# A change to a kernel

A Trainium2 kernel in Tile. Each change is traced through the code before it is run; then its result is given, and at the end why.

## The inputs

From the reference program:

~~~python
D_MODEL = 2048
BATCH = 1
SEQ = 128
DEPTH = 2
DEC_BATCH = 1
DEC_SEQ = 128
PAST_LEN = 128
GRID_W = 64
CHUNK = 128
QBLOCK = 128
A_WIDTH = 1024
A_GROUPS = 8
A_GDIM = A_WIDTH // A_GROUPS
NA_HEADS = 16
NA_HEAD_DIM = 64
NA_WIDTH = NA_HEADS * NA_HEAD_DIM
NA_KH_MAX = 8
NA_KW = 16
D_FF = 4 * D_MODEL
ROPE_THETA = 10000.0
EPS = 1e-6
N_MOD = 6
IN_COLS = 2 * A_WIDTH + 3 * NA_WIDTH + 2 * D_MODEL
SPLITS = [int(s) for s in np.cumsum([A_WIDTH, A_WIDTH, NA_WIDTH, NA_WIDTH, NA_WIDTH, D_MODEL])]
kernel_name = 'hybrid_gmlp_natten_prefix_diffusion_step'
_first_inputs = setup_inputs
_narrow_inputs = setup_inputs
~~~

The reference program's inputs, by name, type and shape:

~~~text
x_prompt: float32 [1, 128, 2048]
x_sample: float32 [1, 128, 2048]
cache_ctx_k: float32 [1, 2, 16, 128, 64]
cache_ctx_v: float32 [1, 2, 16, 128, 64]
c: float32 [1, 2048]
c_ctx: float32 [2048]
w_mod: float32 [2, 2048, 12288]
b_mod: float32 [2, 12288]
g_pre_mix: float32 [2, 2048]
g_post_mix: float32 [2, 2048]
g_pre_ffn: float32 [2, 2048]
g_post_ffn: float32 [2, 2048]
w_in: float32 [2, 2048, 9216]
sgu_ln_g: float32 [2, 1024]
sgu_ln_b: float32 [2, 1024]
sgu_w: float32 [2, 8, 128, 128]
sgu_b: float32 [2, 8, 128]
na_rpb: float32 [2, 16, 15, 31]
w_pa: float32 [2, 1024, 2048]
w_pb: float32 [2, 1024, 2048]
w_out: float32 [2, 2048, 2048]
w_ff1: float32 [2, 2048, 8192]
w_ff2: float32 [2, 8192, 2048]
~~~

## The kernel

This version passes the check below. Parts that the changes do not touch are left out, as marked.

~~~python
import numpy as np
import concourse.bass as bass
import concourse.tile as tile
from concourse import mybir
from concourse.masks import make_identity
F32 = mybir.dt.float32
BF16 = mybir.dt.bfloat16
F32R = mybir.dt.float32r
U8 = mybir.dt.uint8
AF = mybir.ActivationFunctionType
OP = mybir.AluOpType
AX = mybir.AxisListType
D = 2048
T = 256
DEPTH = 2
EPS = 1e-6
NEG = -3.0e38
RAW_BUFS = 6
MOD_BUFS = 4
SPLIT_BUFS = 4
HELD = 10
RAW_HELD = 3
BUFS = 42
S2_BUFS = 6
LEAD = 7
START_MODS = [2, 2, 2, 2, 4, 4, 0]
MOD_QUADS = []
for _l in range(DEPTH):
    for _ms in ((1, 0), (2,), (4, 3), (5,)):
        MOD_QUADS += [(_l, _m, _q) for _q in range(4) for _m in _ms]
BG_LIMIT = 5.0
MOD_LIMIT = [2.0, 2.0, 2.0, 2.0]
START_SPLIT = 3
FINE_MODS = [0, 4, 4, 0, 0, 0, 0]
ENDS = [20, 33, 44, 48]
PE_QUADS = set(range(11)) | {12, 14, 16, 18, 38, 42}
FIN_LAG = 4
MOD_AGE = 4
START_BUFS = 6
PACE = [0.6, 0.92, 0.92, 0.92]
S_START = 60
S_STEP = 4
MOD_ON_PE = [n in PE_QUADS for n in range(48)]
LAST = [11, 4, 11, 4]
CHAIN_AT = (0, 1, 3, 4, 6, 7, 9, 11, 12)
AHEAD = [0] * 9 + [1, 2, 3, 4, 5, 6] + [6] * 6 + [7, 8, 9]
SWAP16 = [i ^ 16 for i in range(32)]
class Job:
    __slots__ = ("src", "raw", "group", "kh", "parts", "mod", "fine", "after")
    def __init__(self, src, group=None, kh=0, mod=None, fine=False):
        self.src, self.group, self.kh, self.mod, self.fine = src, group, kh, mod, fine
        self.raw = self.parts = None
        self.after = 0
class Group:
    __slots__ = ("n", "tok", "rhs", "post", "ps", "part", "acc")
    def __init__(self, n, rhs, post, tok=False):
        self.n, self.rhs, self.post, self.tok = n, rhs, post, tok
        self.ps = self.acc = None
        self.part = False
def _metered(load, key, fn, fixed, per_k):
    def call(out, *a, **k):
        n = 1
        for d in out.shape[1:]:
            n *= d
        load[key] += fixed + per_k * n / 1000.0
        return fn(out, *a, **k)
    return call
class _Meter:
    def __init__(self, load, eng):
        self.load, self.eng = load, eng
    def __getattr__(self, name):
        fast = name in ("tensor_scalar", "tensor_copy")
        return _metered(self.load, "dve", getattr(self.eng, name), 0.08, 0.55 if fast else 1.05)
def body(tc, io):
    nc = tc.nc
    pools = [
        tc.tile_pool(name="const", bufs=1),
        tc.tile_pool(name="u4", bufs=BUFS),
        tc.tile_pool(name="s2", bufs=S2_BUFS),
        tc.tile_pool(name="tiny", bufs=16),
        tc.tile_pool(name="psm", bufs=2, space=bass.MemoryType.PSUM),
        tc.tile_pool(name="psa", bufs=4, space=bass.MemoryType.PSUM),
        tc.tile_pool(name="psd", bufs=1, space=bass.MemoryType.DRAM),
# ... lines 84 to 87 left out
    def u4(dt=F32, name="u4"):
        return u4p.tile([128, 1024], dt, tag="u4", name=name)
    def s2(dt=F32):
        return s2p.tile([128, 512], dt, tag="s2", name="s2")
    def tiny(n):
        return tinyp.tile([128, 16], F32, tag="tiny", name="tiny")[:, :n]
    def aux():
        return psa.tile([128, 512], F32, tag="aux", name="aux")
    def v4(t, n=4):
        return t.rearrange("p (b t) -> p b t", b=n)
    def f(t):
        return t.bitcast(F32)
    load = dict(dve=0.0, act=0.0)
    act = _metered(load, "act", nc.scalar.activation, 0.2, 0.83)
    dve = _Meter(load, nc.vector)
    tt = dve.tensor_tensor
    X = {}
    def load_x(src):
        for c in range(4):
            X[c] = v4(u4())
            nc.sync.dma_start(X[c], src[:, 4 * c:4 * c + 4, :])
    cT = cst.tile([128, 16, 2], F32, name="cT")
    nc.sync.dma_start(cT, io["cT"])
    bmod = cst.tile([128, DEPTH, 6, 16], F32, name="bmod")
    gv = cst.tile([128, DEPTH, 4, 16], F32, name="gv")
    nc.sync.dma_start(bmod, io["bmod"])
    nc.sync.dma_start(gv, io["gv"])
    ropec = cst.tile([128, 2, 128], F32, name="ropec")
    cmask = cst.tile([128, 128], U8, name="cmask")
    csw = cst.tile([128, 16, 32], F32, name="csw")
    dve.memset(csw, 0.0)
    act(csw[:, :, 0:2], cT, AF.Silu)
    sbc = cst.tile([128, 2, D], F32, name="sbc")
    c2 = sbc[:, 0, :32]
    nc.sync.dma_start(c2, io["c2"].rearrange("g (p f) -> (g p) f", f=32))
    act(c2, c2, AF.Silu)
    ident = cst.tile([128, 128], F32, name="ident")
    make_identity(nc, ident)
    ones = cst.tile([128, 128], F32, name="ones")
    dve.memset(ones, 1.0)
    epsb = cst.tile([128, 1], F32, name="epsb")
    dve.memset(epsb, EPS)
    neg = cst.tile([128, 1], F32, name="neg")
    dve.memset(neg, NEG)
    sd = psd.tile([2, D], F32, name="sd")
    mv = cst.tile([128, DEPTH, 6, 16, 2], F32, name="mv")
    junk = cst.tile([128, 1024], BF16, name="junk")
    dump = cst.tile([128, 512], BF16, name="dump")
    gd = psd.tile([DEPTH, 2, 2, D], F32, name="gd")
    ready = set()
    def mat(l, m, kt, g):
        assert (l, m, kt) in ready
        return mv[:, l, m, kt, g:g + 1]
    def derive(l, m, k0, nk):
        ready.update((l, m, k) for k in range(k0, k0 + nk))
        d = mv[:, l, m, k0:k0 + nk, :]
        if m in (1, 4):
            g = gv[:, l, 0 if m == 1 else 2, k0:k0 + nk]
            dve.scalar_tensor_tensor(d, d, 1.0, g[:, :, None].to_broadcast([128, nk, 2]), op0=OP.add, op1=OP.mult)
        elif m in (2, 5):
            g = gv[:, l, 1 if m == 2 else 3, k0:k0 + nk]
            tt(d, d, g[:, :, None].to_broadcast([128, nk, 2]), op=OP.mult)
    def mod_dot(job):
        l, m, q, k = job.mod
        if k == 0:
# ... lines 153 to 164 left out
    bg, bgm = [], []
    def pump(queue):
        if queue:
            try:
                next(queue[0])
            except StopIteration:
                queue.pop(0)
    def drain(queue):
        while queue:
            pump(queue)
    def mod_fin(l, m, k0, nb, accs_ps):
        accs = s2()[:, :128 * nb]
        act(accs, accs_ps[:, :128 * nb], AF.Copy)
        for _ in range(FIN_LAG):
# ... lines 179 to 187 left out
        tt(d, d, bm, op=OP.add)
        derive(l, m, k0, nb)
    def mod_mm(job):
        l, m, q, k = job.mod
        nk, k0, nb = (4, 4 * (k % 4), 2) if job.fine else (2, 2 * k, 4)
# ... lines 193 to 202 left out
    def mod_jobs(n):
        l, m, q = MOD_QUADS[n]
        return [Job(io["wm"][8 * n + k], mod=(l, m, q, k), fine=n < 2) for k in range(8)]
    def quad():
        return v4(u4(F32R)), v4(u4(F32R))
    def rms_cols(src):
        r = tiny(src.shape[1])
        act(r, src, AF.Sqrt, bias=epsb, scale=1.0 / D)
        dve.reciprocal(r, r)
        return r
    def spread(r):
        o = aux()
        for g in range(2):
            nc.tensor.transpose(o[:, 128 * g:128 * g + 128], r[:, g:g + 1].to_broadcast([128, 128]), ident)
        return o
    def fold(acc, sq, first):
        s = v4(sq)
        tt(s[:, 0:2, :], s[:, 0:2, :], s[:, 2:4, :], op=OP.add)
        if first:
            tt(acc, s[:, 0, :], s[:, 1, :], op=OP.add)
        else:
            tt(s[:, 0, :], s[:, 0, :], s[:, 1, :], op=OP.add)
            tt(acc, acc, s[:, 0, :], op=OP.add)
    def h_part(todo, tiles, r2, l, ma, mb, c, steps, flush):
        def finish():
            t, s = todo.pop(0)
            tt(low[:, s, :], t[:, s, :], f(high[:, s, :]), op=OP.subtract)
        t, (high, low) = tiles
        for b0, n in steps:
            s = slice(b0, b0 + n)
            if r2 is not None:
                tt(t[:, s, :], X[c][:, s, :], r2[:, None, :T].to_broadcast([128, n, T]), op=OP.mult)
            for b in range(b0, b0 + n):
                for g in range(2):
                    w = t[:, b, 128 * g:128 * g + 128]
                    sc, sh = mat(l, ma, 4 * c + b, g), mat(l, mb, 4 * c + b, g)
                    if g == 0 or n == 1:
                        dve.tensor_scalar(w, w, sc, sh, op0=OP.mult, op1=OP.add)
                    else:
                        act(w, w, AF.Identity, scale=sc, bias=sh)
            act(high[:, s, :], t[:, s, :], AF.Copy)
            todo.append((t, s))
            if len(todo) > 1:
                finish()
        while flush and todo:
            finish()
    def split(job):
        wh, wl = v4(u4(F32R, "wh"), 2), v4(u4(F32R, "wl"), 2)
        r = v4(job.raw, 2)
        act(wh, r, AF.Copy)
        tt(wl, r, f(wh), op=OP.subtract)
        job.parts = (wh, wl)
    def mm_half(job, gs=(0, 1)):
        G = job.group
        if G.ps is None:
            G.ps = psm.tile([128, 1024], F32, tag="mm", name="mm")
        wh, wl = job.parts
        n = (2 if job.kh < 2 else 4) if G.part else 2 * G.n
        for j in range(2):
            kt = 2 * job.kh + j
            hl = [h[:, kt % 4, :] for h in G.rhs[kt // 4]]
            first, last = kt % n == 0, kt % n == n - 1
            if G.tok:
                for g in gs:
                    o = G.ps[:, 512 * g:512 * g + 512]
                    hh, lo = (h[:, 128 * g:128 * g + 128] for h in hl)
                    nc.tensor.matmul(o, hh, wh[:, j, :], start=first, stop=False)
                    nc.tensor.matmul(o, hh, wl[:, j, :], start=False, stop=False)
                    nc.tensor.matmul(o, lo, wh[:, j, :], start=False, stop=last)
            else:
                hh, lo = hl
                for b in range(4):
                    o = G.ps[:, T * b:T * b + T]
                    s = slice(128 * b, 128 * b + 128)
                    kw = dict(skip_group_check=True)
                    nc.tensor.matmul(o, wh[:, j, s], hh, start=first and b % 2 == 0, stop=False, **kw)
                    nc.tensor.matmul(o, wh[:, j, s], lo, start=False, stop=False, **kw)
                    nc.tensor.matmul(o, wl[:, j, s], hh, start=False, stop=last, **kw)
    def gtiles(src, G):
        return [Job(src[k], G, k) for k in range(G.n)]
    def mixing(l, hs):
        S = {}
        st = S.setdefault
        pre, seq = [], []
        def open_layer():
            S["wsT"] = u4()
            nc.sync.dma_start(S["wsT"], io["wsT"][l])
            for n in ("lng", "lnb", "bs"):
                t = u4()
                nc.sync.dma_start(t, io[n][l:l + 1, :].to_broadcast([128, 1024]))
                S[n] = t
        def post_av(a):
            def post(ps, gs):
                if a == 0 and gs[0] == 0:
                    S["av"] = [u4(), u4()]
                for g in gs:
                    act(S["av"][g][:, 512 * a:512 * a + 512], ps[:, 512 * g:512 * g + 512], AF.Gelu_apprx_tanh)
            return post
        def post_au(a):
            def post(ps):
                t = u4()
                act(t, ps, AF.Gelu_apprx_tanh)
                st("u", []).append(t)
                if a == 0:
                    open_layer()
                else:
                    bg.append(sgu())
            return post
        def sgu():
# ... lines 312 to 322 left out
                dve.scalar_tensor_tensor(ag[:, 2:3], ag[:, 0:1], -1.0, ag[:, 3:4], op0=OP.mult, op1=OP.mult)
                yield
                act(a, a, AF.Identity, scale=ag[:, 3:4], bias=ag[:, 2:3])
                yield
                tt(a, a, S["lng"], op=OP.mult)
                yield
                tt(a, a, S["lnb"], op=OP.add)
                yield
            del S["lng"], S["lnb"]
            ws = v4(S["wsT"], 8)
            bs = v4(S["bs"], 8)
            ya = [quad() for _ in range(2)]
            for k in range(4):
                o = aux()
                for j in range(2):
                    for g in range(2):
                        gi = 2 * k + j
                        nc.tensor.matmul(o[:, T * j + 128 * g:T * j + 128 * g + 128],
                                         S["av"][g][:, 128 * gi:128 * gi + 128], ws[:, gi, :], start=True, stop=True)
                yield
                t = s2()
# ... lines 344 to 348 left out
                yield
                hi, lo = (h[:, 2 * (k % 2):2 * (k % 2) + 2, :] for h in ya[k // 2])
                act(hi, t, AF.Copy)
                yield
                tt(lo, t, f(hi), op=OP.subtract)
            for n in ("av", "u", "wsT", "bs"):
                del S[n]
            S["yav"] += ya
        S["yav"], S["ybv"], S["mg"] = [], [], 0
        def rope(ap):
            sh = v4(s2())
            dve.stream_shuffle(sh, ap, SWAP16)
            tt(ap, ap, ropec[:, 0:1, :].to_broadcast([128, 4, 128]), op=OP.mult)
            yield
            tt(sh, sh, ropec[:, 1:2, :].to_broadcast([128, 4, 128]), op=OP.mult)
            tt(ap, ap, sh, op=OP.add)
        def post_q(a):
            def post(ps):
                t = u4()
                act(t, ps, AF.Copy, scale=0.125)
                st("q", []).append(v4(t))
                bg.append(rope(v4(t)[:, :, 128:]))
            return post
        def post_k(a):
            def post(ps):
                p = v4(ps)
                if a == 0:
                    S["kp"] = u4()
                t = v4(u4())
                nc.sync.dma_start(t[:, :, 128:], io["ckT"][l][:, 4 * a:4 * a + 4, :])
                act(t[:, :, :128], p[:, :, 128:], AF.Copy)
                act(v4(S["kp"], 8)[:, 4 * a:4 * a + 4, :], p[:, :, :128], AF.Copy)
                st("kx", []).append(t)
                bg.append(rope(t[:, :, :128]))
                if a == 1:
                    nc.sync.dma_start(io["state_k"][l], S["kp"])
            return post
        def post_v(a):
            def post(ps, gs):
                if a == 0:
                    S["v"] = [u4(), u4()]
                    load_bias(0)
                    S["cv"] = u4()
                    nc.sync.dma_start(S["cv"], io["cv"][l])
                for g in range(2):
                    act(S["v"][g][:, 512 * a:512 * a + 512], ps[:, 512 * g:512 * g + 512], AF.Copy)
                if a == 1:
                    nc.sync.dma_start(io["state_v"][l], S["v"][0])
                    bg.append(attention())
            return post
        def load_bias(t):
            b = s2()
            nc.sync.dma_start(b, io["bias"][l, t])
            S["bias", t] = b
        def attention():
            yb = [quad() for _ in range(2)]
            for t in range(4):
# ... lines 406 to 417 left out
                P = u4()
                p4 = v4(P)
                for s, e in ((0, 0), (1, 1), (1, 0), (0, 1)):
# ... lines 421 to 423 left out
                    else:
                        act(p4[:, 2 * s:2 * s + 2, 128:], o[:, :, 128:], AF.Copy)
                if t < 3:
                    load_bias(t + 1)
                mx, sm = tiny(4), tiny(4)
                dve.tensor_reduce(mx, p4, axis=AX.X, op=OP.max, negate=True)
                yield
                for i in range(4):
                    act(p4[:, i, :], p4[:, i, :], AF.Exp, bias=mx[:, i:i + 1], scale=1.0, accum_out=sm[:, i:i + 1])
                yield
                dve.reciprocal(sm, sm)
                yield
                for i in range(4):
                    act(p4[:, i, :], p4[:, i, :], AF.Copy, scale=sm[:, i:i + 1])
                yield
                pw, pc = aux(), aux()
                for i in range(4):
                    nc.tensor.transpose(pw[:, 128 * i:128 * i + 128], p4[:, i, :128], ident)
                for i in range(4):
                    nc.tensor.transpose(pc[:, 128 * i:128 * i + 128], p4[:, i, 128:], ident)
                tw, tcx = s2(), s2()
                act(tw, pw, AF.Copy)
                act(tcx, pc, AF.Copy)
                yield
                yield
                o = aux()
                for b in range(2):
                    for e, (w, p) in enumerate(((S["v"][1], tw), (S["cv"], tcx))):
                        for s in range(2):
                            h, i = 2 * (2 * t + b) + s, 2 * s + b
                            nc.tensor.matmul(o[64 * s:64 * s + 64, 128 * b:128 * b + 128], w[:, 64 * h:64 * h + 64],
                                             p[:, 128 * i:128 * i + 128], start=e == 0, stop=e == 1)
                hi, lo = (h[:, 2 * (t % 2):2 * (t % 2) + 2, 128:] for h in yb[t // 2])
                act(hi, v4(o)[:, 0:2, :], AF.Copy)
                yield
                tt(lo, v4(o)[:, 0:2, :], f(hi), op=OP.subtract)
            for t in range(2):
                sc = [aux(), aux()]
                kp = v4(S["kp"], 8)
                for b in range(4):
# ... lines 464 to 468 left out
                P = u4()
# ... lines 470 to 508 left out
        def until(key):
            def go():
                while not S[key]:
                    pump(bg)
            return go
        def post_gate(key):
            def post(ps, gs):
                t = u4()
                act(t, ps, AF.Tanh, scale=0.5)
                S[key] = t
            return post
        def post_pa(j):
            def post(ps, gs):
                t = S.pop("sg")
                dve.scalar_tensor_tensor(t, t, 1.0, ps, op0=OP.add, op1=OP.mult)
                m[j] = t
            return post
        def post_pb(j):
            def post(ps, gs):
                t = S.pop("sg")
                dve.scalar_tensor_tensor(t, t, 1.0, ps, op0=OP.add, op1=OP.mult)
                bg.append(merge(t, m.pop(j)))
            return post
        def merge(t, ma):
            tt(t, t, ma, op=OP.add)
            yield
            yield
            for e in range(2):
                o = aux()
                for b in range(2):
                    for g in range(2):
                        c = 512 * g + 256 * e + 128 * b
                        nc.tensor.transpose(o[:, T * b + 128 * g:T * b + 128 * g + 128], t[:, c:c + 128], ident)
                if e == 0:
                    mg.append(quad())
                    out = mg[-1]
                hi, lo = (h[:, 2 * e:2 * e + 2, :] for h in out)
                act(hi, v4(o, 2), AF.Copy, scale=0.5)
                yield
                yield
                dve.scalar_tensor_tensor(lo, v4(o, 2), 0.5, f(hi), op0=OP.mult, op1=OP.subtract)
                S["mg"] += 1
        def merged(n):
            def go():
                while S["mg"] < n:
                    pump(bg)
            return go
        Y = new_out(l, 2)
        def post_out(o):
            def post(ps, gs):
                if o == 0:
                    load_rows(io["x"] if l == 0 else xd)
                out_stats(Y, ps, o, gs)
            return post
# ... lines 563 to 593 left out
    def new_out(l, m):
        return {"l": l, "m": m, "st": [tiny(4) for _ in range(2)]}
    def load_rows(src):
        for o in range(4):
            X[o] = v4(u4(), 2)
            nc.sync.dma_start(X[o], src[:, o])
    def load_gate(Y):
        def go():
            l, m = Y["l"], Y["m"]
            o = aux()
            nc.tensor.transpose(o[:32, :128], mv[:, l, m].rearrange("p k g -> p (k g)"), ident)
            t = s2()[:32, :128]
            act(t, o[:32, :128], AF.Copy)
            d = gd[l, m // 3]
            nc.sync.dma_start(d.rearrange("g (k p) -> k g p", p=128), t)
            Y["y"] = []
            for k in range(4):
                y = v4(u4(), 2)
                Y["y"].append(y)
                for g in range(2):
                    nc.sync.dma_start(y[:, g, :], d[g:g + 1, 512 * k:512 * k + 512].to_broadcast([128, 512]))
        return go
    def out_stats(Y, src, o, gs):
        src = v4(src, 2)
        for g in gs:
            act(dump, src[:, g, :], AF.Square, accum_out=Y["st"][g][:, o:o + 1])
        for g in gs[::-1]:
            y = Y["y"][o][:, g, :]
            tt(y, src[:, g, :], y, op=OP.mult)
    def ffn(l, hs):
        seq = []
        Y = new_out(l, 5)
        acc = []
        def post_ff1(hid):
            def post(ps):
                t = u4()
                act(t, ps, AF.Relu)
                act(t, t, AF.Square)
                hid.append(quad())
                hi, lo = hid[-1]
                act(hi, v4(t), AF.Copy)
                tt(lo, v4(t), f(hi), op=OP.subtract)
            return post
        def post_ff1_rows(hid):
            def turn(t, g):
                yield
                o = aux()
                for b in range(4):
                    nc.tensor.transpose(o[:, 128 * b:128 * b + 128], t[:, 128 * b:128 * b + 128], ident)
                hi, lo = (h[:, :, 128 * g:128 * g + 128] for h in hid[0])
                act(hi, v4(o), AF.Copy)
                yield
                tt(lo, v4(o), f(hi), op=OP.subtract)
            def post(ps, gs):
                for g in gs:
                    if g == 0:
                        hid.append(quad())
                    t = s2()
                    act(t, ps[:, 512 * g:512 * g + 512], AF.Relu)
                    act(t, t, AF.Square)
                    bg.append(turn(t, g))
            return post
        def post_ff2(c, o):
            def post(ps, gs):
                if c == 0:
                    acc.append(u4())
                    act(acc[o], ps, AF.Copy)
                elif c < 3:
                    tt(acc[o], acc[o], ps, op=OP.add)
                else:
                    for g in gs:
                        w = slice(512 * g, 512 * g + 512)
                        tt(acc[o][:, w], acc[o][:, w], ps[:, w], op=OP.add)
                    out_stats(Y, acc[o], o, gs)
            return post
        for c in range(4):
            hid = []
            for o in range(4):
                rows = c == o == 0
                seq.append(gtiles(io["f1"][l, 4 * c + o],
                                  Group(8, hs, (post_ff1_rows if rows else post_ff1)(hid), rows)))
            for o in range(4):
                seq.append(gtiles(io["f2"][l, o, 8 * c:8 * c + 8], Group(8, hid, post_ff2(c, o), True)))
        return seq, Y
    def chain(Y, hs, nxt, spill, g):
        def rms(st):
            s = tiny(1)
            dve.tensor_reduce(s, st, axis=AX.X, op=OP.add)
            return rms_cols(s)
        r = rms(Y["st"][g])
        yield
        st = tiny(4)
        for o in range(4):
            x = X[o][:, g, :]
            dve.scalar_tensor_tensor(x, Y["y"][o][:, g, :], r, x, op0=OP.mult, op1=OP.add)
            if nxt is None:
                nc.sync.dma_start(io["y"][:, o, g], x)
                continue
            act(dump, x, AF.Square, accum_out=st[:, o:o + 1])
            if spill is not None:
                nc.sync.dma_start(spill[:, o, g], x)
        if nxt is None:
            return
        yield
        r2 = rms(st)
        yield
        ln, ma, mb = nxt
        w = slice(128 * g, 128 * g + 128)
        xr = {}
        def scaled(o):
            if o < 4:
                xr[o] = s2()
                dve.tensor_scalar(xr[o], X[o][:, g, :], r2, None, op0=OP.mult)
        scaled(0)
        yield
        last = None
        for o in range(4):
            if g == 0:
                hs.append(quad())
            scaled(o + 1)
            ps = aux()
            x = xr.pop(o)
            for b in range(4):
                nc.tensor.transpose(ps[:, 128 * b:128 * b + 128], x[:, 128 * b:128 * b + 128], ident)
            if last is not None:
                tt(*last, op=OP.subtract)
            t, ps = v4(s2()), v4(ps)
            if o % 2 == 0:
                for m, src, op in ((ma, ps, OP.mult), (mb, t, OP.add)):
                    mat(ln, m, 4 * o, g), mat(ln, m, 4 * o + 3, g)
                    tt(t, src, mv[:, ln, m, 4 * o:4 * o + 4, g:g + 1].to_broadcast([128, 4, 128]), op=op)
            else:
                for b in range(4):
                    act(t[:, b, :], ps[:, b, :], AF.Identity, scale=mat(ln, ma, 4 * o + b, g),
                        bias=mat(ln, mb, 4 * o + b, g))
            hi, lo = (h[:, :, w] for h in hs[o])
            act(hi, t, AF.Copy)
            last = lo, t, f(hi)
            yield
        tt(*last, op=OP.subtract)
    modi = [0]
    items, loads, mloads, mods = [], [], [], []
    def take_quads(n):
        r = []
        for k in range(modi[0], modi[0] + n):
            r += [(j, MOD_ON_PE[k]) for j in mod_jobs(k)]
        modi[0] += n
        mods.extend(r)
        mloads.extend(j for j, _ in r)
        return r
    def lay(seq):
        for s in seq:
            if not isinstance(s, list):
                items.append(s)
                continue
            for j in s:
                items.append((j, (0, 1), True))
                loads.append(j)
    def lay_halves(jobs, nows=None):
        for g in range(2):
            for k, j in enumerate(jobs):
                if nows is not None:
                    items.append(nows(8 * g + k))
                items.append((j, (g,), g == 1))
        loads.extend(jobs)
    def to_end(n, halves, k):
        def go():
            P["end"] = 8 * n
            pace(halves, k)
        return go
    def pace(halves, k):
        P["t0"], P["m0"] = P["t"], P["md"]
        P["ml"] = MOD_LIMIT[k]
        P["rate"] = (P["end"] - P["md"]) / (halves * PACE[k])
    def need(n):
        def go():
            while P["md"] < 8 * n:
                advance()
                one_mod()
            drain(bgm)
        return go
    def held(on):
        def go():
            P["held"], P["cap"] = on, HELD if on else SPLIT_BUFS
        return go
    def ahead(p):
        P["cap"] = HELD - max(0, p if p < 8 else 8 if p < 16 else p - 8) + AHEAD[p]
    chains = [[], []]
    def step(g, n, *args):
        def go():
            if n == 0:
                chains[g].append(chain(*args, g))
            if n in CHAIN_AT and chains[g]:
                pump(chains[g])
        return go
    hs = [[] for _ in range(2 * DEPTH)]
    def start_rest():
        nc.sync.dma_start(ropec, io["rope"])
        start["m"] = u4()[:, :128]
        nc.sync.dma_start(start["m"], io["cmask"])
        nc.sync.dma_start(sd.rearrange("g (p f) -> (g p) f", f=32), c2)
    def start_mask():
        dve.tensor_copy(cmask, start["m"])
    start = {}
    def start_norm():
        acc = s2()[:, :T]
        for c in range(4):
            sq = u4()
            act(v4(sq), X[c], AF.Square)
            fold(acc, sq, c == 0)
        o = aux()
        for g in range(2):
            nc.tensor.matmul(o[:, 2 * g:2 * g + 2], acc[:, 128 * g:128 * g + 128], ones[:, 0:2], start=True, stop=True)
        act(acc, spread(rms_cols(o[:, 0:4:2]))[:, :T], AF.Copy)
        start["r2"] = acc
        scale_x(0)
    def scale_x(*cs):
        for c in cs:
            tt(X[c], X[c], start["r2"][:, None, :].to_broadcast([128, 4, T]), op=OP.mult)
    def start_h(c, steps=((0, 1), (1, 1), (2, 2))):
        def go():
            drain(bgm)
            if steps[0][0] == 0:
                start["t"] = X[c], quad()
                hs[0].append(start["t"][1])
            if P["cap"] == 0:
                P["cap"] = 1
                advance()
            h_part([], start["t"], None, 0, 1, 0, c, steps, True)
            P["cap"] = SPLIT_BUFS if c == 3 else START_SPLIT
        return go
    def load_s():
        P["free"] = True
        pace(8 * (18 + 4 + 4 - LEAD), 0)
    def spread_s(force=False):
        while P["s"] and (force or P["t"] >= P["s0"]):
            g, k = P["s"].pop(0)
            nc.sync.dma_start(sbc[:, g, k], sd[g:g + 1, k].to_broadcast([128, 1024]))
            P["s0"] += S_STEP
    seqs = [mixing(0, hs[0]), ffn(0, hs[1]), mixing(1, hs[2]), ffn(1, hs[3])]
    lead = seqs[0][0][:LEAD]
    for gt in lead:
        gt[0].group.part = True
    def more(i, n, nxt):
        items.append(n)
        mloads.extend(j for j, _ in nxt[:n])
        del nxt[:n]
    def lead_job(j):
        j.after = len(mloads)
        items.append((j, (0, 1), True))
        loads.append(j)
    first = take_quads(2)
    mods[:] = nxt = [first[8 * m + 4 * c + k] for c in range(2) for m in range(2) for k in range(4)]
    mloads[:] = [j for j, _ in nxt[:8]]
    nxt = nxt[8:]
    load_x(io["xT"])
    items += [4, start_norm, lambda: drain(bgm), 4, start_h(0, ((0, 1), (1, 1))), lambda: scale_x(1, 2, 3)]
    for i, gt in enumerate(lead):
        if i == LEAD - 1:
            items.append(start_h(0, ((2, 2),)))
        lead_job(gt[0])
        more(i, FINE_MODS[i], nxt)
    for q in range(4):
        for i, gt in enumerate(lead):
            if i == LEAD - 1 and q < 3:
                items.append(start_h(q + 1))
            for j in gt[2 * q:2 * q + 2] if q else gt[1:2]:
                lead_job(j)
            if i == 4 and q < 2:
                items.append(start_mask if q else start_rest)
            if q < 3:
                if i == 0:
                    nxt = take_quads(2)
                    del mloads[-16:]
                more(i, START_MODS[i], nxt)
    items.append(load_s)
    xd = psd.tile([128, 4, 2, 512], F32, name="xd")
    take_quads(len(MOD_QUADS) - 8)
    lay(seqs[0][0][LEAD:-LAST[0]])
    for i in range(1, 5):
        seq, Y = seqs[i - 1]
        items += [need((12, 24, 36, 48)[i - 1]), load_gate(Y)]
        lay(seq[-LAST[i - 1]:-1])
        items.insert(len(items) - 8, held(True))
        items.append(need(ENDS[i - 1]))
        args = (Y, hs[i], (i // 2, 1, 0) if i % 2 == 0 else (i // 2, 4, 3), xd if i == 2 else None) if i < 4 else (
            Y, None, None, None)
        def first(p, a=args):
            def go():
                if p >= 8:
                    step(0, p - 8, *a)()
                    ahead(p - 8)
            return go
        lay_halves(seq[-1], first)
        if i == 4:
            items += [step(1, p, *args) for p in range(2)]
            break
        def second(p, a=args):
            def go():
                step(0, p + 8, *a)()
                step(1, p, *a)()
                ahead(p + 8)
            return go
        lay_halves(seqs[i][0][0], second)
        items.append(held(False))
        items.append(to_end(ENDS[i], 8 * (24 if i == 2 else 30), i))
        lay(seqs[i][0][1:-LAST[i]])
    P = dict(held=False, nl=0, nm=0, ns=0, live=0, mlive=0, sp=0, cap=0, md=0, t=0, free=False, ml=0.0, t0=0, m0=0, rate=0.0, s0=S_START,
             s=[(g, slice(k, k + 1024)) for g in range(2) for k in (0, 1024)], end=8 * ENDS[0])
    def fetch(j, name):
        j.raw = u4(name=name)
        j.after = P["t"]
        nc.sync.dma_start(j.raw, j.src)
    def advance():
        while True:
            moved = False
            if P["nm"] < min(len(mloads), P["end"]) and P["mlive"] < MOD_BUFS + (START_BUFS if P["nm"] < 64 else 0):
                fetch(mloads[P["nm"]], "mraw")
                P["mlive"] += 1
                P["nm"] += 1
                moved = True
            if P["nl"] < len(loads) and P["live"] < (RAW_HELD if P["held"] else RAW_BUFS) and loads[P["nl"]].after <= P["nm"]:
                fetch(loads[P["nl"]], "raw")
                P["nl"] += 1
                P["live"] += 1
                moved = True
            if P["ns"] < P["nl"] and P["sp"] < P["cap"]:
                split(loads[P["ns"]])
                P["ns"] += 1
                P["sp"] += 1
                P["live"] -= 1
                moved = True
            if not moved:
                return
    def one_mod():
        j, on_pe = mods[P["md"]]
        if not on_pe:
            spread_s(True)
        (mod_mm if on_pe else mod_dot)(j)
        P["md"] += 1
        P["mlive"] -= 1
    def quota():
        return P["m0"] + P["rate"] * (P["t"] - P["t0"])
    def ease(n):
        for k in load:
            load[k] = max(0.0, load[k] - 2.62 * n)
    for it in items:
        if callable(it):
            if not P["free"]:
                advance()
            it()
        elif isinstance(it, int):
            for _ in range(it):
                advance()
                one_mod()
        else:
            advance()
            job, gs, last = it
            pump(bgm)
            if max(load.values()) < BG_LIMIT:
                pump(bg)
            mm_half(job, gs)
            P["sp"] -= last
            P["t"] += len(gs) / 2 if job.group.tok else 1
            spread_s()
            if P["free"] and P["md"] < min(P["nm"], P["end"], quota()) and P["t"] - mods[P["md"]][0].after >= MOD_AGE:
                if not mods[P["md"]][1]:
                    if load["dve"] < P["ml"]:
                        one_mod()
                elif P["md"] + 1 < P["nm"] and P["t"] - mods[P["md"] + 1][0].after >= MOD_AGE:
                    one_mod()
                    one_mod()
            ease(len(gs) / 2)
            G = job.group
            if G.part and job.kh in (0, 1, 3, 5, 7):
                if job.kh == 0:
                    G.acc = u4()
                    act(G.acc, G.ps, AF.Copy)
                else:
                    tt(G.acc, G.acc, G.ps, op=OP.add)
                G.ps = None
                if job.kh == 7:
                    G.post(*((G.acc, gs) if G.tok else (G.acc,)))
                    G.acc = None
            elif job.kh == G.n - 1:
                G.post(*((G.ps, gs) if G.tok else (G.ps,)))
                if last:
                    G.ps = None
    ms.__exit__(None, None, None)
    for p in reversed(pools):
        p.__exit__(None, None, None)
def _tiles(w):
    n, g = w.shape[-2] // 256, w.shape[-1] // 512
    w = w.reshape(w.shape[:-2] + (n, 2, 128, g, 512))
    w = np.moveaxis(w, -2, -5)
    w = np.swapaxes(w, -3, -2)
    return np.ascontiguousarray(w).reshape(w.shape[:-2] + (1024,))
def _layout(I):
    f32 = np.float32
    L = DEPTH
    A = {}
    xx = np.concatenate([I["x_prompt"][0], I["x_sample"][0]], axis=0)
    A["x"] = xx.reshape(2, 128, 4, 512).transpose(1, 2, 0, 3)
    A["xT"] = xx.T.reshape(16, 128, T).transpose(1, 0, 2)
    cc = np.stack([I["c_ctx"], I["c"][0]], axis=-1)
    A["cT"] = cc.reshape(16, 128, 2).transpose(1, 0, 2)
    A["bmod"] = I["b_mod"].reshape(L, 6, 16, 128).transpose(3, 0, 1, 2)
    A["gv"] = np.stack([I["g_pre_mix"], I["g_post_mix"], I["g_pre_ffn"], I["g_post_ffn"]], axis=1).reshape(
        L, 4, 16, 128).transpose(3, 0, 1, 2)
    A["wi"] = _tiles(I["w_in"])
# ... lines 1004 to 1006 left out
    A["f1"] = _tiles(I["w_ff1"])
    A["f2"] = _tiles(I["w_ff2"])
# ... lines 1009 to 1026 left out
    rows = np.arange(2)
# ... lines 1028 to 1033 left out
    A["cmask"] = np.tile(~ok, (2, 2)).astype(f32)
# ... lines 1035 to 1046 left out
def kernel(**inputs):
# ... lines 1048 to 1051 left out
    io = {}
    for n, a in arrays.items():
        io[n] = nc.dram_tensor(n, a.shape, mybir.dt.from_np(a.dtype), kind="ExternalInput").ap()
    for n, s in (("y", (128, 4, 2, 512)), ("state_k", (DEPTH, 128, 1024)), ("state_v", (DEPTH, 128, 1024))):
        io[n] = nc.dram_tensor(n, s, F32, kind="ExternalOutput").ap()
# ... lines 1057 to 1065 left out
~~~

## The check

Each version is built for the chip and then run in the instruction-level simulator with its race detector on. The run must end, and the outputs must be finite and agree with the reference within bounds. A version can fail by a data race, a semaphore race, a deadlock, NaN or inf, wrong values, a read of memory that it has not written, or a refusal by the build. The simulator fills memory that was never written with NaN and refuses most reads of bytes that still belong to an earlier tile. Tile gives a tile its slot at its first write; tiles of one tag take their slots in the order in which the code first writes them, while other ready work may be reordered; a deadlock over slots is found when the kernel is built.

## Change 1, to the kernel above

~~~diff
--- before.py
+++ after.py
@@ -18,8 +18,8 @@
 RAW_BUFS = 6
 MOD_BUFS = 4
 SPLIT_BUFS = 4
-HELD = 10
-RAW_HELD = 3
+HELD = 11
+RAW_HELD = 2
 BUFS = 42
 S2_BUFS = 6
 LEAD = 7
@@ -29,11 +29,11 @@
     for _ms in ((1, 0), (2,), (4, 3), (5,)):
         MOD_QUADS += [(_l, _m, _q) for _q in range(4) for _m in _ms]
 BG_LIMIT = 5.0
-MOD_LIMIT = [2.0, 2.0, 2.0, 2.0]
+MOD_LIMIT = [4.0, 2.0, 3.0, 2.0]
 START_SPLIT = 3
 FINE_MODS = [0, 4, 4, 0, 0, 0, 0]
-ENDS = [20, 33, 44, 48]
-PE_QUADS = set(range(11)) | {12, 14, 16, 18, 38, 42}
+ENDS = [20, 35, 44, 48]
+PE_QUADS = set(range(11)) | {14}
 FIN_LAG = 4
 MOD_AGE = 4
 START_BUFS = 6
@@ -41,9 +41,10 @@
 S_START = 60
 S_STEP = 4
 MOD_ON_PE = [n in PE_QUADS for n in range(48)]
-LAST = [11, 4, 11, 4]
-CHAIN_AT = (0, 1, 3, 4, 6, 7, 9, 11, 12)
-AHEAD = [0] * 9 + [1, 2, 3, 4, 5, 6] + [6] * 6 + [7, 8, 9]
+LAST = [11, 6, 11, 6]
+CHAIN_AT = (0, 1, 3, 3, 6, 7, 7.5, 9, 10.5, 11, 12.5), (0, 1.5, 3, 3, 6, 8, 8.5, 10, 10.5, 12, 12.5)
+AHEAD = [(0, 0)] * 5 + [(1, 0), (2, 1), (2, 2), (3, 2), (4, 2), (4, 3), (4, 3), (5, 4)] + [(5, 5)] * 3 + [
+    (6, 5), (6, 6), (7, 6), (7, 7), (8, 8), (9, 9), (9, 9), (9, 9)]
 SWAP16 = [i ^ 16 for i in range(32)]
 class Job:
     __slots__ = ("src", "raw", "group", "kh", "parts", "mod", "fine", "after")
@@ -106,12 +107,11 @@
         for c in range(4):
             X[c] = v4(u4())
             nc.sync.dma_start(X[c], src[:, 4 * c:4 * c + 4, :])
+    load_x(io["xT"])
     cT = cst.tile([128, 16, 2], F32, name="cT")
     nc.sync.dma_start(cT, io["cT"])
     bmod = cst.tile([128, DEPTH, 6, 16], F32, name="bmod")
     gv = cst.tile([128, DEPTH, 4, 16], F32, name="gv")
-    nc.sync.dma_start(bmod, io["bmod"])
-    nc.sync.dma_start(gv, io["gv"])
     ropec = cst.tile([128, 2, 128], F32, name="ropec")
     cmask = cst.tile([128, 128], U8, name="cmask")
     csw = cst.tile([128, 16, 32], F32, name="csw")
@@ -119,8 +119,6 @@
     act(csw[:, :, 0:2], cT, AF.Silu)
     sbc = cst.tile([128, 2, D], F32, name="sbc")
     c2 = sbc[:, 0, :32]
-    nc.sync.dma_start(c2, io["c2"].rearrange("g (p f) -> (g p) f", f=32))
-    act(c2, c2, AF.Silu)
     ident = cst.tile([128, 128], F32, name="ident")
     make_identity(nc, ident)
     ones = cst.tile([128, 128], F32, name="ones")
@@ -246,11 +244,14 @@
                 finish()
         while flush and todo:
             finish()
-    def split(job):
-        wh, wl = v4(u4(F32R, "wh"), 2), v4(u4(F32R, "wl"), 2)
-        r = v4(job.raw, 2)
-        act(wh, r, AF.Copy)
-        tt(wl, r, f(wh), op=OP.subtract)
+    def split_high(job):
+        wh = v4(u4(F32R, "wh"), 2)
+        act(wh, v4(job.raw, 2), AF.Copy)
+        job.parts = (wh,)
+    def split_low(job):
+        wh, = job.parts
+        wl = v4(u4(F32R, "wl"), 2)
+        tt(wl, v4(job.raw, 2), f(wh), op=OP.subtract)
         job.parts = (wh, wl)
     def mm_half(job, gs=(0, 1)):
         G = job.group
@@ -329,6 +330,8 @@
                 tt(a, a, S["lnb"], op=OP.add)
                 yield
             del S["lng"], S["lnb"]
+            yield
+            yield
             ws = v4(S["wsT"], 8)
             bs = v4(S["bs"], 8)
             ya = [quad() for _ in range(2)]
@@ -436,6 +439,7 @@
                 for i in range(4):
                     act(p4[:, i, :], p4[:, i, :], AF.Copy, scale=sm[:, i:i + 1])
                 yield
+                yield
                 pw, pc = aux(), aux()
                 for i in range(4):
                     nc.tensor.transpose(pw[:, 128 * i:128 * i + 128], p4[:, i, :128], ident)
@@ -531,6 +535,7 @@
             return post
         def merge(t, ma):
             tt(t, t, ma, op=OP.add)
+            yield
             yield
             yield
             for e in range(2):
@@ -623,27 +628,22 @@
     def ffn(l, hs):
         seq = []
         Y = new_out(l, 5)
-        acc = []
-        def post_ff1(hid):
-            def post(ps):
-                t = u4()
-                act(t, ps, AF.Relu)
-                act(t, t, AF.Square)
-                hid.append(quad())
-                hi, lo = hid[-1]
-                act(hi, v4(t), AF.Copy)
-                tt(lo, v4(t), f(hi), op=OP.subtract)
-            return post
-        def post_ff1_rows(hid):
+        acc, done = [], [0] * 4
+        def turned():
+            while min(done) < 2:
+                pump(bg)
+            done[:] = [0] * 4
+        def post_ff1(hid, o):
             def turn(t, g):
                 yield
-                o = aux()
+                ps = aux()
                 for b in range(4):
-                    nc.tensor.transpose(o[:, 128 * b:128 * b + 128], t[:, 128 * b:128 * b + 128], ident)
-                hi, lo = (h[:, :, 128 * g:128 * g + 128] for h in hid[0])
-                act(hi, v4(o), AF.Copy)
-                yield
-                tt(lo, v4(o), f(hi), op=OP.subtract)
+                    nc.tensor.transpose(ps[:, 128 * b:128 * b + 128], t[:, 128 * b:128 * b + 128], ident)
+                hi, lo = (h[:, :, 128 * g:128 * g + 128] for h in hid[o])
+                act(hi, v4(ps), AF.Copy)
+                yield
+                tt(lo, v4(ps), f(hi), op=OP.subtract)
+                done[o] += 1
             def post(ps, gs):
                 for g in gs:
                     if g == 0:
@@ -669,11 +669,10 @@
         for c in range(4):
             hid = []
             for o in range(4):
-                rows = c == o == 0
-                seq.append(gtiles(io["f1"][l, 4 * c + o],
-                                  Group(8, hs, (post_ff1_rows if rows else post_ff1)(hid), rows)))
+                seq.append(gtiles(io["f1"][l, 4 * c + o], Group(8, hs, post_ff1(hid, o), True)))
             for o in range(4):
-                seq.append(gtiles(io["f2"][l, o, 8 * c:8 * c + 8], Group(8, hid, post_ff2(c, o), True)))
+                jobs = gtiles(io["f2"][l, o, 8 * c:8 * c + 8], Group(8, hid, post_ff2(c, o), True))
+                seq += [jobs[:6], turned, jobs[6:]] if o == 0 else [jobs]
         return seq, Y
     def chain(Y, hs, nxt, spill, g):
         def rms(st):
@@ -706,19 +705,15 @@
                 dve.tensor_scalar(xr[o], X[o][:, g, :], r2, None, op0=OP.mult)
         scaled(0)
         yield
-        last = None
         for o in range(4):
             if g == 0:
                 hs.append(quad())
-            scaled(o + 1)
             ps = aux()
             x = xr.pop(o)
             for b in range(4):
                 nc.tensor.transpose(ps[:, 128 * b:128 * b + 128], x[:, 128 * b:128 * b + 128], ident)
-            if last is not None:
-                tt(*last, op=OP.subtract)
             t, ps = v4(s2()), v4(ps)
-            if o % 2 == 0:
+            if o == 0:
                 for m, src, op in ((ma, ps, OP.mult), (mb, t, OP.add)):
                     mat(ln, m, 4 * o, g), mat(ln, m, 4 * o + 3, g)
                     tt(t, src, mv[:, ln, m, 4 * o:4 * o + 4, g:g + 1].to_broadcast([128, 4, 128]), op=op)
@@ -728,9 +723,11 @@
                         bias=mat(ln, mb, 4 * o + b, g))
             hi, lo = (h[:, :, w] for h in hs[o])
             act(hi, t, AF.Copy)
-            last = lo, t, f(hi)
+            scaled(o + 1)
+            if o:
+                yield
+            tt(lo, t, f(hi), op=OP.subtract)
             yield
-        tt(*last, op=OP.subtract)
     modi = [0]
     items, loads, mloads, mods = [], [], [], []
     def take_quads(n):
@@ -774,20 +771,24 @@
         return go
     def held(on):
         def go():
-            P["held"], P["cap"] = on, HELD if on else SPLIT_BUFS
+            P["held"], P["cap"], P["low"] = on, HELD if on else SPLIT_BUFS, 99
         return go
     def ahead(p):
-        P["cap"] = HELD - max(0, p if p < 8 else 8 if p < 16 else p - 8) + AHEAD[p]
+        own = HELD - max(0, p if p < 8 else 8 if p < 16 else p - 8)
+        P["cap"], P["low"] = own + AHEAD[p][0], own + AHEAD[p][1]
+        advance()
     chains = [[], []]
     def step(g, n, *args):
         def go():
             if n == 0:
-                chains[g].append(chain(*args, g))
-            if n in CHAIN_AT and chains[g]:
+                chains[g][:] = [chain(*args, g)]
+            for _ in range(CHAIN_AT[g].count(n)):
                 pump(chains[g])
         return go
     hs = [[] for _ in range(2 * DEPTH)]
     def start_rest():
+        nc.sync.dma_start(c2, io["c2"].rearrange("g (p f) -> (g p) f", f=32))
+        act(c2, c2, AF.Silu)
         nc.sync.dma_start(ropec, io["rope"])
         start["m"] = u4()[:, :128]
         nc.sync.dma_start(start["m"], io["cmask"])
@@ -816,9 +817,6 @@
             if steps[0][0] == 0:
                 start["t"] = X[c], quad()
                 hs[0].append(start["t"][1])
-            if P["cap"] == 0:
-                P["cap"] = 1
-                advance()
             h_part([], start["t"], None, 0, 1, 0, c, steps, True)
             P["cap"] = SPLIT_BUFS if c == 3 else START_SPLIT
         return go
@@ -846,8 +844,13 @@
     mods[:] = nxt = [first[8 * m + 4 * c + k] for c in range(2) for m in range(2) for k in range(4)]
     mloads[:] = [j for j, _ in nxt[:8]]
     nxt = nxt[8:]
-    load_x(io["xT"])
-    items += [4, start_norm, lambda: drain(bgm), 4, start_h(0, ((0, 1), (1, 1))), lambda: scale_x(1, 2, 3)]
+    def first_split():
+        P["cap"] = 1
+        advance()
+    def small():
+        nc.sync.dma_start(bmod, io["bmod"])
+        nc.sync.dma_start(gv, io["gv"])
+    items += [small, 4, start_norm, lambda: drain(bgm), first_split, 4, start_h(0, ((0, 1), (1, 1))), lambda: scale_x(1, 2, 3)]
     for i, gt in enumerate(lead):
         if i == LEAD - 1:
             items.append(start_h(0, ((2, 2),)))
@@ -883,6 +886,7 @@
                 if p >= 8:
                     step(0, p - 8, *a)()
                     ahead(p - 8)
+                    step(0, p - 7.5, *a)()
             return go
         lay_halves(seq[-1], first)
         if i == 4:
@@ -890,15 +894,17 @@
             break
         def second(p, a=args):
             def go():
+                step(1, p, *a)()
                 step(0, p + 8, *a)()
-                step(1, p, *a)()
                 ahead(p + 8)
+                step(0, p + 8.5, *a)()
+                step(1, p + 0.5, *a)()
             return go
         lay_halves(seqs[i][0][0], second)
         items.append(held(False))
         items.append(to_end(ENDS[i], 8 * (24 if i == 2 else 30), i))
         lay(seqs[i][0][1:-LAST[i]])
-    P = dict(held=False, nl=0, nm=0, ns=0, live=0, mlive=0, sp=0, cap=0, md=0, t=0, free=False, ml=0.0, t0=0, m0=0, rate=0.0, s0=S_START,
+    P = dict(held=False, nh=0, done=0, low=99, nl=0, nm=0, ns=0, live=0, mlive=0, cap=0, md=0, t=0, free=False, ml=0.0, t0=0, m0=0, rate=0.0, s0=S_START,
              s=[(g, slice(k, k + 1024)) for g in range(2) for k in (0, 1024)], end=8 * ENDS[0])
     def fetch(j, name):
         j.raw = u4(name=name)
@@ -917,10 +923,13 @@
                 P["nl"] += 1
                 P["live"] += 1
                 moved = True
-            if P["ns"] < P["nl"] and P["sp"] < P["cap"]:
-                split(loads[P["ns"]])
+            if P["nh"] < P["nl"] and P["nh"] - P["done"] < P["cap"]:
+                split_high(loads[P["nh"]])
+                P["nh"] += 1
+                moved = True
+            if P["ns"] < P["nh"] and P["ns"] - P["done"] < P["low"]:
+                split_low(loads[P["ns"]])
                 P["ns"] += 1
-                P["sp"] += 1
                 P["live"] -= 1
                 moved = True
             if not moved:
@@ -936,7 +945,7 @@
         return P["m0"] + P["rate"] * (P["t"] - P["t0"])
     def ease(n):
         for k in load:
-            load[k] = max(0.0, load[k] - 2.62 * n)
+            load[k] = max(0.0, load[k] - 2.9 * n)
     for it in items:
         if callable(it):
             if not P["free"]:
@@ -953,7 +962,7 @@
             if max(load.values()) < BG_LIMIT:
                 pump(bg)
             mm_half(job, gs)
-            P["sp"] -= last
+            P["done"] += last
             P["t"] += len(gs) / 2 if job.group.tok else 1
             spread_s()
             if P["free"] and P["md"] < min(P["nm"], P["end"], quota()) and P["t"] - mods[P["md"]][0].after >= MOD_AGE:
@@ -977,8 +986,7 @@
                     G.acc = None
             elif job.kh == G.n - 1:
                 G.post(*((G.ps, gs) if G.tok else (G.ps,)))
-                if last:
-                    G.ps = None
+                G.ps = None
     ms.__exit__(None, None, None)
     for p in reversed(pools):
         p.__exit__(None, None, None)
~~~

### Trace

1. Hunks in order.
 - Constants: `HELD` 10→11, `RAW_HELD` 3→2, new limits and `ENDS`, fewer `PE_QUADS`, `LAST` 4→6 for ffn. `CHAIN_AT` becomes two tuples with half steps, and `AHEAD` a list of 24 pairs.
 - `load_x` moves to the front; the `bmod`/`gv` loads move to `small`; `c2` moves to `start_rest`.
 - `split` becomes `split_high` and `split_low` (tag u4).
 - Extra `yield`s in sgu, attention and merge.
 - ffn: every f1 group is `tok`, with `turn` generators through s2 and aux, and a `turned` barrier after six f2 jobs.
 - `chain`: subtraction is placed after a mid `yield`; `scaled(o + 1)` comes later.
 - `held`, `ahead` and `step` are rewritten; `first` and `second` gain half-step calls.
 - `advance` uses `nh`, `ns`, `done`, `low`; `ease` takes 2.9; `G.ps = None` after every post.

2. Start-up. Are `bmod` and `gv` written before use? `items += [small, 4, start_norm, ...` runs `small` before the first `one_mod`. `mod_fin` is partly left out, but it is reached only from mods. `c2` is written in `start_rest`, and then `sd` is filled from it. Vector mods call `spread_s(True)`. The first eight quads all lie in `set(range(11))`, so no vector mod precedes `start_rest`. This closes.

3. Split counters. `wh, wl = job.parts` needs `ns` above the job's index.
 - During the first half `low` is 99 and `cap` 11, so the eight held jobs are ready.
 - At `ahead(8)`, `done` is 8, own is 3, and the pair is (3, 2): low total 8+5 = 13, and job 8 is needed.
 - At `ahead(12)`: 8+7 = 15, needed 13. At `ahead(15)`: 8+8 = 16, needed 16.
 - At `ahead(23)`: `done` is 15, own is -4, the pair is (9, 9), bound 20.
 - `AHEAD` has 5+8+3+8 = 24 entries, so index 23 exists. All reads find both parts.

4. Slots of tag u4 (42) at the end of an ffn. Live are hid 8, X 4, y 4, the last acc 1, splits 22 and raws 2, which is 41. Mod raws are zero there, because `need(ENDS[i - 1])` consumed everything up to `end`. When the chain first calls `quad()`, at index 6, the splits have fallen to 7+6, so there is room. The printed lines show no cycle.

5. `G.ps = None` after the first half. Does the second half lose data? With `gs=(1,)` a fresh psm tile gets columns 512 to 1023 only. `post_av` loops over `gs`, `out_stats` loops over `gs`, and `post_ff2` with c = 3 uses `ps[:, w]` per g. Nothing reads the unwritten half.

6. ffn turns. Does an f2 job read an unwritten `hid`? Each turn takes 3 pumps, so one group's two turns take 6.
 - The turns of o = 2 have all 8 jobs of o = 3 to run.
 - The turns of o = 3 have the six jobs before `turned`, and `hid[3]` is first read at kh = 6.
 - Load gating: after a post, act rises by about 2.5, and a split adds 1.05, below 5.0. The full cost of `mod_dot` is left out, but ffn allows it only below `MOD_LIMIT` 2.0.
 - `while min(done) < 2` ends, since eight turns were queued.
 - `seq[-6:-1]` is jobs[:6], turned, jobs[6:] and two groups, which is right for `LAST` 6.

7. Chain positions between layers. The generator now needs: next 1 rms, 2 residual, 3 r2, 4 scaled(0), 5 all of o = 0, then 6/7, 8/9 and 10/11 for o = 1, 2, 3. Each tuple has 11 entries.
 - Chain 0: the 5th entry is 6, before the first half's p = 0. The 7th is 7.5, reached by `step(0, p - 7.5)` at p = 15. The 9th is 10.5 (p = 2), needed at p = 4. The 11th is 12.5 (p = 4), needed at p = 6.
 - Chain 1: the 5th is 6, needed at p = 8; the 7th is 8.5, needed at 10; the 9th is 10.5, needed at 12; the 11th is 12.5, needed at 14.
 - The half values come from `step(1, p + 0.5)`. Between layers every read has its writer.

8. The last layer, i = 4. `nxt` is None, so the chain needs two pumps: the first ends at the `yield` after `r = rms(Y["st"][g])`, and the second runs the loop with `nc.sync.dma_start(io["y"][:, o, g], x)`.
 - g = 0: `first` calls `step(0, 0)` at p = 8 and `step(0, 1)` at p = 9. `CHAIN_AT[0]` holds 0 and 1, so two pumps happen and y for g = 0 is stored.
 - g = 1: the only calls are in the unchanged line `items += [step(1, p, *args) for p in range(2)]`, followed by `break`. `step(1, 0)` creates the chain and pumps once, since `CHAIN_AT[1].count(0)` is 1.
 - `step(1, 1)` evaluates `for _ in range(CHAIN_AT[g].count(n))` with g = 1 and n = 1. The tuple is `(0, 1.5, 3, 3, 6, 8, ...)`, so the count is 0 and nothing is pumped.

9. Is the missing pump made up elsewhere? `second` holds the half-step calls for chain 1, but it is defined after the `break`. After the item loop come only `ms.__exit__` and the pool exits; `chains` is never drained. `io["y"][:, o, g]` is the only printed writer of y, and `kernel` (partly left out) only declares the outputs before the body. Before the change a shared tuple containing 1 gave both chains their second pump. So `y[:, :, 1, :]`, the sample half of the output, has no write at all.

10. s2 (6 slots) in the new turns. Two tiles wait per group, a chain holds at most two after each step, and `mod_fin` one. The overlap of chain 1 with the post at the end of half 0 gives at most about five, so this is not a clear fault.

11. Weighing. Everything up to the last chain traces as sound, and the fault of steps 8 and 9 is certain on every schedule. It neither blocks the build nor hangs, because a missing store waits on nothing. The output half stays as the simulator left it, and never-written memory is NaN. The forecast is therefore non-finite output in y, with a slot deadlock as a smaller alternative.

Verdict before the run: it produces NaN or inf (chance of passing: 3 in 100).

### Result

The version produced NaN or inf.

~~~text
output 0 (1, 128, 2048): relative error 2.854e-06 (under 2e-2 is asked for); farthest at (0, 125, 928): 34.37953186035156 for 34.37895202636719
output 1 (1, 128, 2048): relative error nan (under 2e-2 is asked for); farthest at (0, 0, 0): nan for -13.636969566345215; 262144 of 262144 elements are not finite
output 2 (1, 2, 16, 128, 64): relative error 2.398e-06 (under 2e-2 is asked for); farthest at (0, 1, 7, 109, 41): 21.582664489746094 for 21.582834243774414
output 3 (1, 2, 16, 128, 64): relative error 2.409e-06 (under 2e-2 is asked for); farthest at (0, 0, 10, 12, 7): 26.407323837280273 for 26.407466888427734
~~~

## Trying a fix

Steps 8 and 9 found it: output 1's 262144 of 262144 non-finite elements are 128 x 2048, the g = 1 half of `y`. `range(2)` asks for 1, but `CHAIN_AT[1]` holds 1.5. The last call must name 1.5, which leaves the between-layer tuple alone.

~~~diff
--- before.py
+++ after.py
@@ -891,5 +891,5 @@
         lay_halves(seq[-1], first)
         if i == 4:
-            items += [step(1, p, *args) for p in range(2)]
+            items += [step(1, p, *args) for p in (0, 1.5)]
             break
         def second(p, a=args):
~~~

`CHAIN_AT[1]` counts 0 and 1.5 once each, so chain 1 is created, pumped to its first `yield`, then pumped through its four stores. The loop adds no tile beyond those already live. The remaining risk is a wrong value or race in the g = 1 path, which the NaN hid; the pump positions of step 7 hold, and outputs 0, 2 and 3 were accurate, so passing is very likely. Chance of passing: 95 in 100.

The patched version passed the check.

The run confirms that chain 1's second pump was all that was missing and that the g = 1 values hidden by NaN are within bounds; the patched version was not run on a chip. The patch cures the fault and gives up no part of the change. "The last call must name 1.5" is too strong: a direct second `pump(chains[1])` would serve as well.

## Why change 1 failed

The deciding rule comes from the code: a generator does only what it is pumped to do, and `step` pumps only at positions that its own tuple lists. Before the change the one shared `CHAIN_AT` contained 1, so the unchanged `range(2)` line gave chain 1 both of its pumps. A chip would be harmed too, by the code: no instruction writes that half of `y`, whatever the buffer holds (not run).

The trace in hindsight. The forecast was right. Step 8 decided it with the count of 0 for n = 1, and step 9 closed the way out by showing that `second` lies after the `break` and that `chains` is never drained; both hold. Step 2 leaned on the left-out `mod_fin`, step 6 left the cost of `mod_dot` open, and step 10's "at most about five" was an estimate. The failing version was built and ran to its end, and the patched version passed with its u4 and s2 tiles unchanged, which settles the slot doubts of steps 4, 10 and 11 for the check.

To carry over. When a schedule that advances generators at listed positions is changed to per-stream or fractional positions, match every call site, the last layer's tail included, against the new list and count the pumps up to the last store.
